# A change to a kernel

A Trainium2 kernel in Tile for eight cores. Each change is traced through the code before it is run; then its result is given, and at the end why.

## The reference

~~~python
import jax, jax.numpy as jnp
from jax import lax
import numpy as np
D_MODEL = 1024
BATCH = 1
SEQ = 512
DEPTH = 1
HEAD_DIM = 64
FOX_HEADS = 8
SWA_Q_HEADS = 8
SWA_KV_HEADS = 2
SWA_GROUP = SWA_Q_HEADS // SWA_KV_HEADS
WINDOW = 128
Q_BLOCK = 128
D_FF = 2816
ROPE_THETA = 10000.0
RMS_EPS = 1e-6
FOX_WIDTH = FOX_HEADS * HEAD_DIM
SWA_Q_WIDTH = SWA_Q_HEADS * HEAD_DIM
SWA_KV_WIDTH = SWA_KV_HEADS * HEAD_DIM
IN_SPLIT_SIZES = (FOX_WIDTH, FOX_WIDTH, FOX_WIDTH, FOX_HEADS, SWA_Q_WIDTH, SWA_KV_WIDTH, SWA_KV_WIDTH, D_MODEL, D_MODEL)
IN_COLS = sum(IN_SPLIT_SIZES)
kernel_name = "hybrid_fox_swa_sink_macaron"
def rms_norm(x, g):
    xf = x.astype(jnp.float32)
    y = xf * lax.rsqrt(jnp.mean(xf * xf, axis=-1, keepdims=True) + RMS_EPS) * g.astype(jnp.float32)
    return y.astype(x.dtype)
def swiglu(h, w_gate, w_up, w_down):
    return (jax.nn.silu(h @ w_gate) * (h @ w_up)) @ w_down
def rope_tables(seq_len, dtype):
    inv_freq = 1.0 / (ROPE_THETA ** (jnp.arange(0, HEAD_DIM, 2, dtype=jnp.float32) / HEAD_DIM))
    ang = jnp.arange(seq_len, dtype=jnp.float32)[:, None] * inv_freq[None, :]
    return jnp.cos(ang).astype(dtype), jnp.sin(ang).astype(dtype)
def apply_rope(x, cos, sin):
    x1, x2 = jnp.split(x, 2, axis=-1)
    c = cos[None, :, None, :]
    s = sin[None, :, None, :]
    return jnp.concatenate([x1 * c - x2 * s, x2 * c + x1 * s], axis=-1)
def fox_attention(q, k, v, log_f):
    B, S, H, dh = q.shape
    nb = S // Q_BLOCK
    scale = dh ** -0.5
    cum = jnp.cumsum(log_f, axis=1).transpose(0, 2, 1)
    qb = q.reshape(B, nb, Q_BLOCK, H, dh).transpose(1, 0, 2, 3, 4)
    cb = cum.reshape(B, H, nb, Q_BLOCK).transpose(2, 0, 1, 3)
    key_pos = jnp.arange(S)
    def block(args):
        i, q_i, c_i = args
        s = jnp.einsum('bqhd,bkhd->bhqk', q_i, k).astype(jnp.float32) * scale
        s = s + (c_i[..., :, None] - cum[:, :, None, :])
        q_pos = i * Q_BLOCK + jnp.arange(Q_BLOCK)
        causal = key_pos[None, :] <= q_pos[:, None]
        s = jnp.where(causal, s, -jnp.inf)
        p = jax.nn.softmax(s, axis=-1).astype(v.dtype)
        return jnp.einsum('bhqk,bkhd->bqhd', p, v)
    out = lax.map(block, (jnp.arange(nb), qb, cb))
    return out.transpose(1, 0, 2, 3, 4).reshape(B, S, H * dh)
def swa_sink_attention(q, k, v, sinks):
    B, S, Hq, dh = q.shape
    nb = S // WINDOW
    scale = dh ** -0.5
    qb = q.reshape(B, nb, WINDOW, SWA_KV_HEADS, SWA_GROUP, dh)
    def band(t):
        tb = t.reshape(B, nb, WINDOW, SWA_KV_HEADS, dh)
        prev = jnp.pad(tb, ((0, 0), (1, 0), (0, 0), (0, 0), (0, 0)))[:, :-1]
        return jnp.concatenate([prev, tb], axis=2)
    kb, vb = band(k), band(v)
    s = jnp.einsum('bnqhgd,bnkhd->bnhgqk', qb, kb).astype(jnp.float32) * scale
    q_off = jnp.arange(WINDOW)[:, None] + WINDOW
    k_off = jnp.arange(2 * WINDOW)[None, :]
    diff = q_off - k_off
    in_window = (diff >= 0) & (diff < WINDOW)
    exists = (jnp.arange(nb)[:, None] * WINDOW + k_off - WINDOW) >= 0
    mask = in_window[None] & exists[:, None, :]
    s = jnp.where(mask[None, :, None, None], s, -jnp.inf)
    sink = jnp.broadcast_to(sinks.astype(jnp.float32).reshape(1, 1, SWA_KV_HEADS, SWA_GROUP, 1, 1), s.shape[:-1] + (1,))
    p = jax.nn.softmax(jnp.concatenate([s, sink], axis=-1), axis=-1)[..., :-1].astype(v.dtype)
    out = jnp.einsum('bnhgqk,bnkhd->bnqhgd', p, vb)
    return out.reshape(B, S, Hq * dh)
def hybrid_mixer(h, w_in, forget_bias, sinks, w_branch_fox, w_branch_swa, w_out, cos, sin):
    B, S, _ = h.shape
    proj = h @ w_in
    cuts = [int(c) for c in np.cumsum(IN_SPLIT_SIZES)[:-1]]
    q_a, k_a, v_a, f_a, q_b, k_b, v_b, gate_a, gate_b = jnp.split(proj, cuts, axis=-1)
    log_f = jax.nn.log_sigmoid(f_a.astype(jnp.float32) + forget_bias.astype(jnp.float32))
    o_a = fox_attention(q_a.reshape(B, S, FOX_HEADS, HEAD_DIM), k_a.reshape(B, S, FOX_HEADS, HEAD_DIM),
                        v_a.reshape(B, S, FOX_HEADS, HEAD_DIM), log_f)
    qr = apply_rope(q_b.reshape(B, S, SWA_Q_HEADS, HEAD_DIM), cos, sin)
    kr = apply_rope(k_b.reshape(B, S, SWA_KV_HEADS, HEAD_DIM), cos, sin)
    o_b = swa_sink_attention(qr, kr, v_b.reshape(B, S, SWA_KV_HEADS, HEAD_DIM), sinks)
    merged = jax.nn.sigmoid(gate_a) * (o_a @ w_branch_fox) + jax.nn.sigmoid(gate_b) * (o_b @ w_branch_swa)
    return merged @ w_out
def setup_float32(seed: int = 0) -> dict:
    key = jax.random.key(0)
    ks = jax.random.split(key, 20)
    f32 = jnp.float32
    def dense(k, fan_in, fan_out):
        return jax.random.normal(k, (DEPTH, fan_in, fan_out), f32) * fan_in ** -0.5
    def gain(k):
        return 1.0 + 0.05 * jax.random.normal(k, (DEPTH, D_MODEL), f32)
    return {
        "x": jax.random.normal(ks[0], (BATCH, SEQ, D_MODEL), f32),
        "ffn1_pre_g": gain(ks[1]),
        "ffn1_post_g": gain(ks[2]),
        "ffn1_w_gate": dense(ks[3], D_MODEL, D_FF),
        "ffn1_w_up": dense(ks[4], D_MODEL, D_FF),
        "ffn1_w_down": dense(ks[5], D_FF, D_MODEL),
        "mix_pre_g": gain(ks[6]),
        "mix_post_g": gain(ks[7]),
        "w_in": dense(ks[8], D_MODEL, IN_COLS),
        "fox_forget_bias": 1.0 + 3.0 * jax.random.uniform(ks[9], (DEPTH, FOX_HEADS), f32),
        "swa_sinks": 0.5 * jax.random.normal(ks[10], (DEPTH, SWA_Q_HEADS), f32),
        "w_branch_fox": dense(ks[11], FOX_WIDTH, D_MODEL),
        "w_branch_swa": dense(ks[12], SWA_Q_WIDTH, D_MODEL),
        "w_out": dense(ks[13], D_MODEL, D_MODEL),
        "ffn2_pre_g": gain(ks[14]),
        "ffn2_post_g": gain(ks[15]),
        "ffn2_w_gate": dense(ks[16], D_MODEL, D_FF),
        "ffn2_w_up": dense(ks[17], D_MODEL, D_FF),
        "ffn2_w_down": dense(ks[18], D_FF, D_MODEL),
    }
def reference_float32(x, ffn1_pre_g, ffn1_post_g, ffn1_w_gate, ffn1_w_up, ffn1_w_down,
              mix_pre_g, mix_post_g, w_in, fox_forget_bias, swa_sinks,
              w_branch_fox, w_branch_swa, w_out,
              ffn2_pre_g, ffn2_post_g, ffn2_w_gate, ffn2_w_up, ffn2_w_down):
    S = x.shape[1]
    cos, sin = rope_tables(S, x.dtype)
    for l in range(DEPTH):
        h = swiglu(rms_norm(x, ffn1_pre_g[l]), ffn1_w_gate[l], ffn1_w_up[l], ffn1_w_down[l])
        x = x + 0.5 * rms_norm(h, ffn1_post_g[l])
        h = hybrid_mixer(rms_norm(x, mix_pre_g[l]), w_in[l], fox_forget_bias[l], swa_sinks[l],
                         w_branch_fox[l], w_branch_swa[l], w_out[l], cos, sin)
        x = x + rms_norm(h, mix_post_g[l])
        h = swiglu(rms_norm(x, ffn2_pre_g[l]), ffn2_w_gate[l], ffn2_w_up[l], ffn2_w_down[l])
        x = x + 0.5 * rms_norm(h, ffn2_post_g[l])
    return x
_drawn_inputs = setup_float32
def setup_float32(seed=0):
    import zlib
    import numpy as np
    out = dict(_drawn_inputs(seed))
    spreads = {}
    factors = {'swa_sinks': 8.0, 'ffn2_post_g': 3.62}
    for name, (base, spread) in spreads.items():
        noise = np.random.default_rng([zlib.crc32(name.encode()), seed]).standard_normal(out[name].shape)
        drawn = base * np.exp(spread * noise) if base else spread * noise
        out[name] = __import__('jax').numpy.asarray(drawn.astype(out[name].dtype))
    for name, factor in factors.items():
        out[name] = (out[name] * factor).astype(out[name].dtype)
    return out
def setup_inputs():
    return {k: jnp.asarray(v).astype(jnp.bfloat16) for k, v in setup_float32(0).items()}
def reference(**inputs):
    out = reference_float32(**{k: v.astype(jnp.float32) for k, v in inputs.items()})
    return jax.tree.map(lambda v: v.astype(jnp.bfloat16), out)
~~~

## The kernel

This version passes the check below. Parts that the changes do not touch are left out, as marked.

~~~python
import numpy as np
from concourse import bass, mybir
ACT = mybir.ActivationFunctionType
ALU = mybir.AluOpType
AX = mybir.AxisListType
BF = mybir.dt.bfloat16
F32 = mybir.dt.float32
CORES = ("core_a", "core_b", "hbm")
P = 128
D, KT = 1024, 8
NQ, T, TO = 4, 128, 16
FF, FP = 352, 384
EPS = 1e-6
def input_shard_spec():
    spec = {}
    for n in ("ffn1", "ffn2"):
        spec[n + "_w_gate"] = (None, None, CORES)
        spec[n + "_w_up"] = (None, None, CORES)
        spec[n + "_w_down"] = (None, CORES, None)
    spec["w_branch_fox"] = (None, None, CORES)
    spec["w_branch_swa"] = (None, None, CORES)
    spec["w_out"] = (None, CORES, None)
# ... lines 23 to 30 left out
class Streams:
    def __init__(self):
        self.live, self.free, self.done, self.n = [], {}, {}, 0
        self.queue, self.held = [], False
        self.slots = {"mm": [0.0] * 4, "sc": [0.0] * 2, "tr": [0.0], "st": [0.0]}
# ... lines 36 to 44 left out
    def spawn(self, gen, t=0.0):
        self.live.append([t, self.n, gen])
        self.n += 1
    def run(self):
        parked = []
        while self.live or parked or self.queue:
            self.live.sort(key=lambda s: (s[0], s[1]))
            if self.queue and not self.held:
                pe = self.free.get("PE", 0.0)
                best = min(self.queue, key=lambda e: (max(pe, e[0][0]), e[1]))
                at = max(pe, best[0][0])
                if not self.live or at <= self.live[0][0]:
                    self.queue.remove(best)
                    best[0][0] = at
                    self.live.insert(0, best[0])
                    self.held = True
            if not self.live:
                raise RuntimeError("streams wait for events nobody sets: %s" % [p[1] for p in parked])
# ... lines 63 to 69 left out
            if kind == "at":
                cur[0] = max(cur[0], what[1])
            elif kind == "spawn":
                self.spawn(what[1], cur[0])
            elif kind == "get":
# ... lines 75 to 77 left out
            elif kind == "put":
# ... lines 79 to 85 left out
            elif kind == "set":
# ... lines 87 to 91 left out
            elif kind == "wait":
# ... lines 93 to 97 left out
            else:
                start = max(cur[0], self.free.get(kind, 0.0))
                self.free[kind] = start + what[1]
                cur[0] = start + what[1] + what[2]
def V(n, c=1.04):
    return ("DVE", 70 + n * c, 170.0)
def A(n):
    return ("ACT", 75 + n * 0.833, 200.0)
def G(n):
    return ("POOL", n, 100.0)
def M(n, cols=T, lat=200.0):
    return ("PE", n * max(29.0, cols / 1.95 + 2.5), lat)
def NET(kb):
    return ("NET", kb * 22.7, 650.0)
def kernel(tc, ins, outs):
    nc = tc.nc
    out = outs[0]
    rope_d = nc.inline_tensor(rope_const())
    E = mybir.EngineType
    with (
        tc.sbuf_pool(name="persist", bufs=1) as per,
        tc.sbuf_pool(name="work", bufs=4) as wk,
        tc.psum_pool(name="ps", bufs=1) as ps,
    ):
        def mm_ps(shape):
            return ps.tile(shape, F32, name="mm", tag="mm", bufs=4)
        def sc_ps(shape, dt=F32):
            return ps.tile(shape, dt, name="sc", tag="sc", bufs=2)
        def tr_ps(shape, dt=BF):
            return ps.tile(shape, dt, name="tr", tag="tr", bufs=1)
        def st_ps(shape, dt=F32):
            return ps.tile(shape, dt, name="st", tag="st", bufs=1)
        Q = range(NQ)
        snd_rs = [per.tile([P, 8, P], BF, name=f"srs{q}") for q in Q]
        rcv_rs = [[per.tile([P, 8, P], BF, name=f"rrs{l}{q}") for q in Q] for l in range(3)]
        snd_ag = [[per.tile([P, P], BF, name=f"sag{l}{q}") for q in Q] for l in range(4)]
        rcv_ag = [[per.tile([P, 8, P], BF, name=f"rag{l}{q}") for q in Q] for l in range(4)]
        snd_o = [per.tile([P, P], BF, name=f"so{q}") for q in Q]
        rcv_o = [per.tile([P, 8, P], BF, name=f"ro{q}") for q in Q]
        shared = [t[:] for l in rcv_rs + rcv_ag for t in l] + [t[:] for t in rcv_o]
        gu = [[per.tile([P, KT, FP], BF, name=f"gu{l}{j}") for j in range(2)] for l in range(2)]
        wd = [per.tile([P, 3, D], BF, name=f"wd{l}") for l in range(2)]
        wp = per.tile([P, KT, 4, P], BF, name="wp")
        wv = per.tile([P, KT, 129], BF, name="wv")
        wb = per.tile([P, 8, P], BF, name="wb")
        wo = per.tile([P, D], BF, name="wo")
# ... lines 144 to 149 stand in the diff
        eps = per.tile([P, 1], F32, name="eps")
        ident = per.tile([P, P], BF, name="ident")
        swap = per.tile([P, P], BF, name="swap")
        ones = per.tile([P, P], BF, name="ones")
        maskc = per.tile([P, P], BF, name="maskc")
        maskpc = per.tile([P, 2 * P], F32, name="maskpc")
        tri = per.tile([P, P], F32, name="tri")
        qf = per.tile([P, 512], BF, name="qf")
        kf = per.tile([P, 512], BF, name="kf")
        qs = per.tile([P, 512], BF, name="qs")
        ks = per.tile([P, 512], BF, name="ks")
        vsb = per.tile([P, 4, P], BF, name="vsb")
        C = per.tile([P, 512], F32, name="C")
        nsk = per.tile([P, 2], F32, name="nsk")
        fbf = per.tile([P, 1], F32, name="fbf")
        gsig = [per.tile([P, 2, T], F32, name=f"gsig{q}") for q in Q]
        xres = [per.tile([P, P], F32, name=f"xres{q}") for q in Q]
        def load_gu(l, eng):
            n = ("ffn1", "ffn2")[l]
            for j, w in enumerate(("_w_gate", "_w_up")):
                for kk in (0, 4):
                    eng.dma_start(
                        out=gu[l][j][:, kk : kk + 4, 0:FF],
                        in_=ins[n + w][0].rearrange("(k p) f -> p k f", p=P)[:, kk : kk + 4, :],
                    )
        def load_wd(l, eng):
# ... lines 176 to 214 stand in the diff
            )
        nc.vector.memset(ident[:], 0.0)
        tri_fill(ident[:], ALU.not_equal, 1.0)
        nc.vector.memset(eps[:], EPS)
        nc.vector.memset(ones[:], 1.0 / D)
        for j in range(2):
            nc.vector.memset(gu[0][j][:, :, FF:FP], 0.0)
        nc.vector.memset(wd[0][96:128, 2, :], 0.0)
        nc.vector.memset(maskc[:], 0.0)
        tri_fill(maskc[:], ALU.is_ge, -1e38)
        nc.vector.memset(maskpc[:], 0.0)
        tri_fill(maskpc[:, 0:P], ALU.is_gt, -1e38, sign=-1)
        tri_fill(maskpc[:, P : 2 * P], ALU.is_ge, -1e38)
        nc.vector.memset(tri[:], -1.0)
        tri_fill(tri[:], ALU.is_ge, 0.0, sign=-1)
        for j in range(2):
            nc.gpsimd.memset(gu[1][j][:, :, FF:FP], 0.0)
        nc.gpsimd.memset(wd[1][96:128, 2, :], 0.0)
        for t in (qf, kf, qs, ks):
            nc.gpsimd.memset(t[64:128, :], 0.0)
        for b in (0, 64):
            nc.gpsimd.tensor_copy(swap[:, b : b + 32], ident[:, b + 32 : b + 64])
# ... lines 237 to 243 stand in the diff
            def a2a(dst, src):
                s = next(sems)
                inc = cc.remote_dma_broadcast_einops(
                    dst[:], src[:], remote_sem=s, rearrange="R p S f -> S p R f"
                )
                cc.wait_inc(s, inc, acquire=[dst[:]])
            def allgather(dst, src):
                s = next(sems)
                inc = cc.remote_dma_broadcast_einops(dst[:], src, remote_sem=s, repeat="R p f -> S p R f")
                cc.wait_inc(s, inc, acquire=[dst[:]])
            def gain(i):
                return gT[:, 8 * i : 8 * i + 8].unsqueeze(2).broadcast_to([P, 8, TO])
            def v3(ap):
# ... lines 257 to 284 stand in the diff
                yield M(1, 48)
                nc.vector.tensor_copy(gT[:, 8:48], g[:, 8:48])
                yield V(40)
                yield ("put", "st")
                for i in (1, 5):
# ... lines 290 to 296 stand in the diff
                yield G(500)
            def agr(l, q):
                ag = rcv_ag[l][q]
# ... lines 300 to 306 stand in the diff
                            pt[:, j, :], gu[l][w][:, k, P * j : P * j + P], rhs(k), start=k == 0, stop=k == KT - 1
                        )
                        if k in (3, 7):
                            yield M(4, lat=0.0)
                return pt
            def ffn(l, q, prio, src, post, nxt):
                tag = f"{l}{q}"
                yield ("wait", f"ag{src}{q}")
                yield ("get", "mm")
                yield ("lock", (prio, q))
# ... lines 317 to 329 stand in the diff
                    yield ("get", "mm")
                    pd = mm_ps([P, 2, T])
                    for e in range(2):
                        m = 2 * i + e
                        for j in range(3):
                            nc.tensor.matmul(
                                pd[:, e, :], wd[l][:, j, m * P : (m + 1) * P], hT[:, j, :], start=j == 0, stop=j == 2
                            )
                    yield M(6, lat=0.0)
# ... lines 339 to 350 stand in the diff
                    nc.scalar.activation(s[:], i[:], f, bias=b, scale=sc)
                    yield A(3 * T)
# ... lines 353 to 359 stand in the diff
                nc.vector.tensor_tensor(hT[:], cs[0][:], pu[:], ALU.mult)
# ... lines 361 to 366 stand in the diff
                yield ("PE", 0.0, 200.0)
                if i % 2:
                    nc.vector.tensor_copy(o, a)
                    yield V(2 * T)
                else:
                    nc.scalar.activation(o, a, ACT.Copy)
                    yield A(2 * T)
                yield ("put", "mm")
                yield ("set", ev)
            def rstd(src, name):
                sq = wk.tile([P, P], BF, name="sq", bufs=4)
                nc.scalar.activation(sq[:], src, ACT.Square)
                yield A(P)
                yield ("get", "st")
                st = st_ps([P, TO])
                for m in range(8):
                    nc.tensor.matmul(st[:], ones[:], sq[:, m * TO : (m + 1) * TO], start=m == 0, stop=m == 7)
                yield M(8, 32)
                r = wk.tile([P, TO], F32, name=name, bufs=4)
                nc.scalar.activation(r[:], st[:], ACT.Ln, bias=eps[:])
                yield A(TO)
                yield ("put", "st")
                nc.scalar.activation(r[:], r[:], ACT.Exp, scale=-0.5)
                yield A(TO)
                return r
            def prenorm(l, q, pre, ev):
                xg = wk.tile([P, P], F32, name="xg")
                nc.vector.tensor_tensor(v3(xg[:]), v3(xres[q][:]), gain(pre), ALU.mult)
                yield ("DVE", 203.0, 0.0)
                r = yield from rstd(xres[q][:], "r2")
                nc.vector.tensor_tensor(v3(snd_ag[l][q][:]), v3(xg[:]), bc(r[:]), ALU.mult)
                yield V(P)
                allgather(rcv_ag[l][q], snd_ag[l][q][:])
                yield NET(32)
                yield ("set", ev)
            def exchange(l, q, rs, post, nxt):
                for i in range(4):
                    yield ("wait", f"{rs}{i}")
# ... lines 405 to 407 left out
                a4 = wk.tile([P, 4, P], BF, name="a4", bufs=3)
                a2 = wk.tile([P, 2, P], BF, name="a2")
                hs = wk.tile([P, P], F32, name="hs")
                hg = wk.tile([P, P], F32, name="hg")
                nc.vector.tensor_tensor(a4[:], r[:, 0:4, :], r[:, 4:8, :], ALU.add)
                yield V(512, 0.52)
                nc.vector.tensor_tensor(a2[:], a4[:, 0:2, :], a4[:, 2:4, :], ALU.add)
                yield V(256, 0.52)
                nc.vector.tensor_tensor(hs[:], a2[:, 0, :], a2[:, 1, :], ALU.add)
                yield V(P)
                nc.vector.tensor_tensor(v3(hg[:]), v3(hs[:]), gain(post), ALU.mult)
                yield ("DVE", 203.0, 0.0)
                r1 = yield from rstd(hs[:], "r1")
                nc.vector.tensor_tensor(v3(hg[:]), v3(hg[:]), bc(r1[:]), ALU.mult)
                yield V(P)
                if nxt is None:
                    yield from final(q, hg)
                    return
                nc.vector.tensor_tensor(xres[q][:], xres[q][:], hg[:], ALU.add)
                yield V(P)
                yield from prenorm(nxt, q, 2 * nxt, f"ag{nxt}{q}")
            def final(q, hg):
                nc.vector.tensor_tensor(snd_ag[3][q][:], xres[q][:], hg[:], ALU.add)
                yield V(P)
                rcv = rcv_ag[3][q]
                allgather(rcv, snd_ag[3][q][:])
# ... lines 434 to 440 stand in the diff
                yield ("DVE", 400.0, 200.0)
# ... lines 442 to 448 stand in the diff
                yield V(512)
                yield ("put", "tr")
                nc.sync.dma_start(out=out[0, T * q : T * q + T, :], in_=ob[:])
# ... lines 452 to 458 stand in the diff
                yield ("DVE", 400.0, 0.0)
                def ptile(i, dst):
                    for k in range(KT):
                        nc.tensor.matmul(dst, wp[:, k, i, :], rhs(k), start=k == 0, stop=k == KT - 1)
                        if k in (3, 7):
                            yield M(4, lat=0.0)
                yield ("get", "mm", 2)
                yield ("get", "sc")
                yield ("lock", (2, q))
                p1 = mm_ps([P, T])
                yield from ptile(1, p1[:])
                yield ("spawn", rope_part(q, p1))
                p0 = mm_ps([P, T])
                yield from ptile(0, p0[:])
                yield ("spawn", qk_part(q, p0))
                pv = sc_ps([P, 129])
                for k in range(KT):
                    nc.tensor.matmul(pv[:], agk[:, k, :], wv[:, k, :], start=k == 0, stop=k == KT - 1)
                    if k in (3, 7):
                        yield M(4, 129, lat=0.0)
                yield ("spawn", v_part(q, pv))
                yield ("unlock",)
                yield ("spawn", attn(q))
                yield ("get", "mm")
                yield ("lock", (2.5, q))
                pg = mm_ps([P, 2, T])
                for i in range(2):
                    yield from ptile(2 + i, pg[:, i, :])
                yield ("unlock",)
                yield ("spawn", gate_part(q, pg))
                yield ("wait", f"ago{q}")
                yield ("get", "mm", 2)
                yield ("lock", (3, q))
                ro = rcv_o[q]
                pa, pb = mm_ps([P, T]), mm_ps([P, T])
                for r in range(8):
                    nc.tensor.matmul(pa[:], wb[0:64, r, :], ro[0:64, r, :], start=r == 0, stop=r == 7)
                    nc.tensor.matmul(pb[:], wb[64:128, r, :], ro[64:128, r, :], start=r == 0, stop=r == 7)
                yield M(9)
# ... lines 498 to 504 stand in the diff
                yield V(T)
                yield ("put", "mm", 2)
                nc.vector.tensor_tensor(mg[:], ma[:], mb[:], ALU.add)
                yield V(T)
                yield ("lock", (3, q))
                for i in range(4):
                    yield ("get", "mm")
                    pt = mm_ps([P, 2, T])
                    for e in range(2):
                        m = 2 * i + e
                        nc.tensor.matmul(pt[:, e, :], wo[:, m * P : (m + 1) * P], mg[:], start=True, stop=True)
                    yield M(2, lat=0.0)
                    yield ("spawn", scatter(i, pt, q, f"rsm{q}{i}"))
                yield ("unlock",)
                yield ("spawn", exchange(1, q, f"rsm{q}", 3, 2))
            def qk_part(q, p0):
                cs = slice(T * q, T * q + T)
                yield ("PE", 0.0, 200.0)
                nc.scalar.activation(qf[0:64, cs], p0[0:64, :], ACT.Copy, scale=0.125)
                yield A(T)
                nc.scalar.activation(kf[0:64, cs], p0[64:128, :], ACT.Copy)
                yield A(T)
                yield ("put", "mm")
                yield ("set", f"qk{q}")
# ... lines 529 to 535 stand in the diff
                nc.vector.tensor_tensor(rc[:], p1[:], rope[:, 0, cs], ALU.mult)
                yield V(T)
                yield ("put", "mm")
                yield ("get", "sc")
                pr = sc_ps([P, T])
                nc.tensor.matmul(pr[:], swap[:], qk[:], start=True, stop=True)
                yield M(1)
                rs = wk.tile([P, T], F32, name="rs", bufs=2)
                nc.vector.tensor_tensor(rs[:], pr[:], rope[:, 1, cs], ALU.mult)
                yield V(T)
                yield ("put", "sc")
                nc.gpsimd.tensor_tensor(rc[:], rc[:], rs[:], ALU.add)
                yield G(430)
                nc.gpsimd.tensor_scalar(qs[0:64, cs], rc[0:64, :], 0.125, None, ALU.mult)
                yield G(300)
                nc.gpsimd.tensor_copy(ks[0:64, cs], rc[64:128, :])
                yield G(300)
                yield ("set", f"rope{q}")
            def v_part(q, pv):
                cs = slice(T * q, T * q + T)
                yield ("PE", 0.0, 200.0)
                z = wk.tile([P, 1], F32, name="z")
                e = wk.tile([P, 1], F32, name="e")
                lf = wk.tile([P, 1], F32, name="lf")
                nc.scalar.activation(e[:], pv[:, 128:129], ACT.Abs, bias=fbf[:])
                yield A(2)
                nc.vector.tensor_scalar(z[:], pv[:, 128:129], fbf[:], 0.0, ALU.add, ALU.min)
                nc.scalar.activation(e[:], e[:], ACT.Exp, scale=-1.0)
                yield A(2)
                nc.scalar.activation(e[:], e[:], ACT.Ln, bias=1.0)
                yield A(2)
                nc.scalar.activation(vsb[:, q, :], pv[:, 0:128], ACT.Copy)
                yield ("ACT", 190.0, 0.0)
                yield ("put", "sc")
                lb = wk.tile([P, P], F32, name="lb", bufs=2)
                nc.vector.tensor_tensor(lf[:], z[:], e[:], ALU.subtract)
                yield V(2)
                nc.vector.tensor_copy(lb[:], lf[:].broadcast_to([P, P]))
                yield V(128)
                yield ("get", "sc")
                cps = sc_ps([P, T])
                nc.tensor.matmul(cps[:], lb[:], tri[:], start=True, stop=True)
                yield M(4)
                if q == 0:
                    nc.vector.tensor_copy(C[:, cs], cps[:])
                else:
                    nc.vector.tensor_scalar(C[:, cs], cps[:], C[:, T * q - 1 : T * q], None, ALU.add)
# ... lines 583 to 588 stand in the diff
                nc.vector.tensor_scalar(g[:], pg[:], -40.0, None, ALU.max)
                yield V(2 * T)
                yield ("put", "mm")
                for f, b, s in ((ACT.Exp, 0.0, -1.0), (ACT.Ln, 1.0, 1.0), (ACT.Exp, 0.0, -1.0)):
                    nc.scalar.activation(g[:], g[:], f, bias=b, scale=s)
                    yield A(2 * T)
            def attn(q):
                for w in (f"qk{q}", f"rope{q}", f"C{q}"):
                    yield ("wait", w)
                qc = slice(P * q, P * q + P)
                nk = P * (q + 1)
                n2 = P if q == 0 else 2 * P
                nb = n2 // P
                k0 = nk - n2
                yield ("get", "sc", 2)
                sf = sc_ps([P, 512])
                nc.tensor.matmul(sf[:, 0:nk], qf[:, qc], kf[:, 0:nk], start=True, stop=False)
                nc.tensor.matmul(sf[:, nk - P : nk], ident[:], maskc[:], start=False, stop=True)
                yield M(1, nk + P, 0.0)
                ssw = sc_ps([P, 2 * P])
                nc.tensor.matmul(ssw[:, 0:n2], qs[:, qc], ks[:, k0:nk], start=True, stop=True)
                yield M(1, n2)
                st = wk.tile([P, 8], F32, name="stt", bufs=4)
                s2 = wk.tile([P, 512], F32, name="s2", bufs=2)
                nc.vector.tensor_tensor_reduce(
                    s2[:, 0:nk], sf[:, 0:nk], C[:, 0:nk], -1.0, 3e38, ALU.add, ALU.min, st[:, 0:1]
                )
                yield V(nk)
                yield ("put", "sc")
                pf = wk.tile([P, 512], BF, name="pf", bufs=2)
                nc.scalar.activation(
                    pf[:, 0:nk], s2[:, 0:nk], ACT.Exp, scale=-1.0, bias=st[:, 0:1], accum_out=st[:, 1:2]
                )
                s3 = wk.tile([P, 2 * P], F32, name="s3", bufs=2)
                nc.vector.tensor_tensor_reduce(
                    s3[:, 0:n2], ssw[:, 0:n2], maskpc[:, 2 * P - n2 :], -1.0, nsk[:, 0:1], ALU.add, ALU.min, st[:, 2:3]
                )
                yield V(n2)
                yield ("put", "sc")
                psw = wk.tile([P, 2 * P], BF, name="psw", bufs=3)
                nc.scalar.activation(
                    psw[:, 0:n2], s3[:, 0:n2], ACT.Exp, scale=-1.0, bias=st[:, 2:3], accum_out=st[:, 3:4]
                )
                yield A(nk)
                yield A(n2)
                nc.scalar.activation(st[:, 4:5], nsk[:, 1:2], ACT.Exp, bias=st[:, 2:3])
                yield A(1)
                yield ("get", "tr")
                tp = tr_ps([P, 768])
                for b in range(q + 1):
                    nc.tensor.transpose(tp[:, b * P : b * P + P], pf[:, b * P : b * P + P], ident[:])
                for b in range(nb):
                    nc.tensor.transpose(tp[:, nk + b * P : nk + b * P + P], psw[:, b * P : b * P + P], ident[:])
                yield M(q + 1 + nb, P)
                pT = wk.tile([P, 768], BF, name="pT", bufs=2)
                nc.vector.tensor_copy(pT[:, 0 : nk + n2], tp[:, 0 : nk + n2])
                yield V(nk + n2, 0.52)
                yield ("put", "tr")
                nc.vector.tensor_scalar(st[:, 3:4], st[:, 3:4], st[:, 4:5], None, ALU.add)
                nc.vector.reciprocal(st[:, 5:6], st[:, 1:2])
                nc.vector.reciprocal(st[:, 6:7], st[:, 3:4])
                yield ("get", "sc")
                po = sc_ps([P, P])
                for b in range(q + 1):
                    nc.tensor.matmul(
                        po[:, 0:64], pT[:, b * P : b * P + P], vsb[:, b, 0:64], start=b == 0, stop=b == q
                    )
                for b in range(nb):
                    nc.tensor.matmul(
                        po[:, 64:128],
                        pT[:, nk + b * P : nk + b * P + P],
                        vsb[:, q + 1 - nb + b, 64:128],
                        start=b == 0,
                        stop=b == nb - 1,
# ... lines 663 to 669 stand in the diff
                yield ("put", "sc")
                yield ("get", "tr")
                ot = tr_ps([P, P])
                nc.tensor.transpose(ot[:], ob[:], ident[:])
                yield M(1, P)
                nc.scalar.activation(snd_o[q][:], ot[:], ACT.Copy)
                yield A(P)
                yield ("put", "tr")
# ... lines 678 to 683 stand in the diff
                S.spawn(mixer(q))
                S.spawn(ffn(1, q, 4, 2, 5, None))
            S.spawn(gains_late())
            S.run()
~~~

## The check

Each version is built for the chip and then run in the instruction-level simulator with its race detector on. The run must end, and the outputs must be finite and agree with the reference within bounds. A version can fail by a data race, a semaphore race, a deadlock, NaN or inf, wrong values, a read of memory that it has not written, or a refusal by the build. The simulator fills memory that was never written with NaN and refuses most reads of bytes that still belong to an earlier tile. Tile gives a tile its slot at its first write; tiles of one tag take their slots in the order in which the code first writes them, while other ready work may be reordered; a deadlock over slots is found when the kernel is built.

## Change 1, to the kernel above

~~~diff
--- before.py
+++ after.py
@@ -144,6 +144,9 @@
         rope = per.tile([P, 2, 512], F32, name="rope")
         gsm = per.tile([48, P], BF, name="gsm")
         gT = per.tile([P, 48], F32, name="gT")
+        x0 = wk.tile([P, D], BF, name="x0", tag="agk", bufs=3)
+        xg0 = wk.tile([P, KT, T], BF, name="xg0", tag="agk", bufs=3)
+        R0 = per.tile([P, T], F32, name="R0")
         xo = [per.tile([32, D], BF, name=f"xo{i}") for i in range(2)]
         fb = per.tile([P, 1], BF, name="fb")
         sk = per.tile([P, 1], BF, name="sk")
@@ -176,39 +179,68 @@
             w = ins[("ffn1", "ffn2")[l] + "_w_down"][0]
             eng.dma_start(out=wd[l][:, 0:2, :], in_=w[0:256, :].rearrange("(k p) f -> p k f", p=P))
             eng.dma_start(out=wd[l][0:96, 2, :], in_=w[256:352, :])
+        own = (1, 2, 3, 0)
+        nc.sync.dma_start(out=x0[:], in_=ins["x"][0, 0:T, :])
+        gains = ("ffn1_pre_g", "ffn1_post_g", "mix_pre_g", "mix_post_g", "ffn2_pre_g", "ffn2_post_g")
+        def load_gain(i, eng):
+            eng.dma_start(out=gsm[8 * i : 8 * i + 8, :], in_=ins[gains[i]][0].rearrange("(k p) -> k p", p=P))
+        load_gain(0, nc.scalar)
         apid = nc.scalar.partition_id()
-        for q in Q:
+        for i, q in enumerate(own):
             nc.scalar.dma_start(
-                out=xo[q // 2][TO * (q % 2) : TO * (q % 2) + TO, :], in_=ins["x"][0, bass.ds(apid * TO + T * q, TO), :]
-            )
-        gains = ("ffn1_pre_g", "ffn1_post_g", "mix_pre_g", "mix_post_g", "ffn2_pre_g", "ffn2_post_g")
-        for i, g in enumerate(gains):
-            (nc.sync if i < 1 else nc.gpsimd).dma_start(
-                out=gsm[8 * i : 8 * i + 8, :], in_=ins[g][0].rearrange("(k p) -> k p", p=P)
+                out=xo[i // 2][TO * (i % 2) : TO * (i % 2) + TO, :], in_=ins["x"][0, bass.ds(apid * TO + T * q, TO), :]
             )
         nc.scalar.preload_act_table_set("natural_log_exp_and_others")
         load_gu(0, nc.sync)
         load_wd(0, nc.sync)
+        for i in range(1, 6):
+            load_gain(i, nc.sync)
         pid = nc.sync.partition_id()
         win = ins["w_in"][0].rearrange("(k p) c -> p k c", p=P)
         grp = pid // 4
-        nc.sync.dma_start(out=wp[:, :, 1, 0:64], in_=win[:, :, bass.ds(pid * 64 + 1544, 64)])
-        nc.sync.dma_start(out=wp[:, :, 1, 64:128], in_=win[:, :, bass.ds(grp * 64 + 2056, 64)])
-        nc.sync.dma_start(out=wp[:, :, 0, 0:64], in_=win[:, :, bass.ds(pid * 64, 64)])
-        nc.sync.dma_start(out=wp[:, :, 0, 64:128], in_=win[:, :, bass.ds(pid * 64 + 512, 64)])
-        nc.sync.dma_start(out=wv[:, :, 0:64], in_=win[:, :, bass.ds(pid * 64 + 1024, 64)])
-        nc.sync.dma_start(out=wv[:, :, 64:128], in_=win[:, :, bass.ds(grp * 64 + 2184, 64)])
-        nc.sync.dma_start(out=wv[:, :, 128:129], in_=win[:, :, bass.ds(pid + 1536, 1)])
-        nc.sync.dma_start(out=fb[:], in_=ins["fox_forget_bias"][0:1, bass.ds(pid, 1)].broadcast_to([P, 1]))
-        nc.sync.dma_start(out=sk[:], in_=ins["swa_sinks"][0:1, bass.ds(pid, 1)].broadcast_to([P, 1]))
-        nc.sync.dma_start(out=rope[:], in_=rope_d[:])
-        nc.sync.dma_start(out=wp[:, :, 2, :], in_=win[:, :, bass.ds(pid * 128 + 2312, 128)])
-        nc.sync.dma_start(out=wp[:, :, 3, :], in_=win[:, :, bass.ds(pid * 128 + 3336, 128)])
-        nc.sync.dma_start(out=wb[0:64, :, :], in_=ins["w_branch_fox"][0].rearrange("(r p) c -> p r c", p=64))
-        nc.sync.dma_start(out=wb[64:128, :, :], in_=ins["w_branch_swa"][0].rearrange("(r p) c -> p r c", p=64))
-        nc.sync.dma_start(out=wo[:], in_=ins["w_out"][0])
-        load_gu(1, nc.sync)
-        load_wd(1, nc.sync)
+        def win_load(dst, start, n):
+            return lambda: nc.sync.dma_start(out=dst, in_=win[:, :, bass.ds(start, n)])
+        def gu_load(l, j, kk):
+            w = ins[("ffn1", "ffn2")[l] + ("_w_gate", "_w_up")[j]][0].rearrange("(k p) f -> p k f", p=P)
+            return lambda: nc.sync.dma_start(out=gu[l][j][:, kk : kk + 4, 0:FF], in_=w[:, kk : kk + 4, :])
+        def wb_load(b, name):
+            return lambda: nc.sync.dma_start(
+                out=wb[b : b + 64, :, :], in_=ins[name][0].rearrange("(r p) c -> p r c", p=64)
+            )
+        def one_load(dst, src):
+            return lambda: nc.sync.dma_start(out=dst, in_=src)
+        groups = {
+            "hT00": (
+                wp[0:1, 0, 1, 0:1],
+                win_load(wp[:, :, 1, 0:64], pid * 64 + 1544, 64),
+                win_load(wp[:, :, 1, 64:128], grp * 64 + 2056, 64),
+                one_load(rope[:], rope_d[:]),
+            ),
+            "hT01": (
+                wp[0:1, 0, 0, 0:1],
+                win_load(wp[:, :, 0, 0:64], pid * 64, 64),
+                win_load(wp[:, :, 0, 64:128], pid * 64 + 512, 64),
+                win_load(wv[:, :, 0:64], pid * 64 + 1024, 64),
+                win_load(wv[:, :, 64:128], grp * 64 + 2184, 64),
+                win_load(wv[:, :, 128:129], pid + 1536, 1),
+                one_load(fb[:], ins["fox_forget_bias"][0:1, bass.ds(pid, 1)].broadcast_to([P, 1])),
+                one_load(sk[:], ins["swa_sinks"][0:1, bass.ds(pid, 1)].broadcast_to([P, 1])),
+            ),
+            "hT02": (
+                wp[0:1, 0, 2, 0:1],
+                win_load(wp[:, :, 2, :], pid * 128 + 2312, 128),
+                win_load(wp[:, :, 3, :], pid * 128 + 3336, 128),
+            ),
+            "hT03": (
+                wb[0:1, 0, 0:1],
+                wb_load(0, "w_branch_fox"),
+                wb_load(64, "w_branch_swa"),
+                one_load(wo[:], ins["w_out"][0]),
+            ),
+            "C0": (gu[1][0][0:1, 0, 0:1], gu_load(1, 0, 0), gu_load(1, 0, 4)),
+            "C1": (gu[1][1][0:1, 0, 0:1], gu_load(1, 1, 0), gu_load(1, 1, 4)),
+            "C2": (wd[1][0:1, 0, 0:1], lambda: load_wd(1, nc.sync)),
+        }
         def tri_fill(t, keep_op, fill, base=0, sign=1):
             nc.gpsimd.affine_select(
                 out=t, in_=t, pattern=[[-sign, P]], compare_op=keep_op, fill=fill, base=base, channel_multiplier=sign
@@ -237,7 +269,7 @@
             nc.gpsimd.tensor_copy(swap[:, b + 32 : b + 64], ident[:, b : b + 32])
         with (
             tc.collective(replica_groups=[list(range(8))], shared_outs=shared, sems=32) as cc,
-            tc.manual_schedule(engines={E.PE, E.DVE, E.Activation, E.Pool}),
+            tc.manual_schedule(engines={E.PE, E.DVE, E.Activation, E.Pool, E.SP}),
         ):
             sems = iter(cc.sems)
             S = Streams()
@@ -257,28 +289,63 @@
                 return ap.rearrange("p (m t) -> p m t", t=TO)
             def bc(r):
                 return r.unsqueeze(1).broadcast_to([P, 8, TO])
-            def start():
+            def let_go(ev, src):
+                dst, *loads = groups[ev]
+                nc.gpsimd.tensor_copy(dst, src)
+                for load in loads:
+                    load()
+            def start0():
                 yield ("at", 2700.0)
                 yield ("get", "st")
                 yield ("get", "tr")
                 g = st_ps([P, 8], BF)
                 nc.tensor.transpose(g[:], gsm[0:8, :], ident[0:8, 0:8])
-                yield M(1, 8)
                 nc.vector.tensor_copy(gT[:, 0:8], g[:])
-                yield V(8)
+                tp = tr_ps([P, KT, T])
+                for k in range(KT):
+                    nc.tensor.transpose(tp[:, k, :], x0[:, k * P : (k + 1) * P], ident[:])
+                    if k % 4 == 3:
+                        yield M(4, 220)
+                        h = slice(k - 3, k + 1)
+                        gb = gT[:, h].unsqueeze(2).broadcast_to([P, 4, T])
+                        nc.vector.tensor_tensor(xg0[:, h, :], tp[:, h, :], gb, ALU.mult)
+                        yield ("DVE", 600.0, 0.0)
                 yield ("put", "st")
+                yield ("set", "ag00")
+                sq = wk.tile([P, KT, T], BF, name="agk", tag="agk", bufs=3)
+                yield ("at", 5300.0)
+                for k in (0, 4):
+                    nc.scalar.activation(sq[:, k : k + 4, :], tp[:, k : k + 4, :], ACT.Square)
+                    yield A(512)
+                yield ("put", "tr")
+                yield ("get", "st")
+                st = st_ps([P, T])
+                for k in range(KT):
+                    nc.tensor.matmul(st[:], ones[:], sq[:, k, :], start=k == 0, stop=k == 7)
+                yield M(8)
+                nc.scalar.activation(R0[:], st[:], ACT.Ln, bias=eps[:])
+                yield A(T)
+                yield ("put", "st")
+                nc.scalar.activation(R0[:], R0[:], ACT.Exp, scale=-0.5)
+                yield A(T)
+                yield ("set", "R0")
+            def start():
+                yield ("at", 5000.0)
+                yield ("get", "tr")
                 for i in range(2):
                     tp = tr_ps([P, KT, 32])
                     for k in range(KT):
                         nc.tensor.transpose(tp[:, k, :], xo[i][:, k * P : (k + 1) * P], ident[0:32, 0:32])
                     yield M(8, 64)
-                    for q in (2 * i, 2 * i + 1):
-                        nc.vector.tensor_copy(v3(xres[q][:]), tp[:, :, TO * (q % 2) : TO * (q % 2) + TO])
+                    for j in range(2):
+                        q = own[2 * i + j]
+                        nc.vector.tensor_copy(v3(xres[q][:]), tp[:, :, TO * j : TO * j + TO])
                         yield V(P)
-                        yield ("spawn", prenorm(0, q, 0, f"ag0{q}"))
+                        if q:
+                            yield ("spawn", prenorm(0, q, 0, f"ag0{q}"))
                 yield ("put", "tr")
             def gains_late():
-                yield ("at", 13000.0)
+                yield ("at", 11500.0)
                 yield ("get", "st")
                 g = st_ps([P, 48], BF)
                 nc.tensor.transpose(g[:], gsm[:], ident[0:48, 0:48])
@@ -290,7 +357,7 @@
                     c = gT[:, 8 * i : 8 * i + 8]
                     nc.vector.tensor_scalar(c, c, 0.5, None, ALU.mult)
                     yield V(8)
-                yield ("at", 16000.0)
+                yield ("wait", "hT02")
                 nc.gpsimd.tensor_scalar(nsk[:, 0:1], sk[:], -1.0, None, ALU.mult)
                 nc.gpsimd.tensor_copy(nsk[:, 1:2], sk[:])
                 nc.gpsimd.tensor_copy(fbf[:], fb[:])
@@ -300,7 +367,7 @@
                 return lambda k: ag[:, :, k * TO : (k + 1) * TO]
             def tiles3(l, w, q, src):
                 pt = mm_ps([P, 3, T])
-                rhs = agr(src, q)
+                rhs = agr(src, q) if (l, q) != (0, 0) else lambda k: xg0[:, k, :]
                 for j in range(3):
                     for k in range(KT):
                         nc.tensor.matmul(
@@ -317,13 +384,13 @@
                 pg = yield from tiles3(l, 0, q, src)
                 yield ("unlock",)
                 cs = []
-                yield ("spawn", silu_part(pg, cs))
+                yield ("spawn", silu_part(pg, cs, (l, q) == (0, 0)))
                 yield ("get", "mm")
                 yield ("lock", (prio, q))
                 pu = yield from tiles3(l, 1, q, src)
                 yield ("unlock",)
                 hT = wk.tile([P, 3, T], BF, name="hT", bufs=3)
-                yield ("spawn", up_part(pu, cs, hT, "hT" + tag))
+                yield ("spawn", up_part(pu, cs, hT, "hT" + tag, (l, q) == (0, 0)))
                 yield ("wait", "hT" + tag)
                 yield ("lock", (prio, q))
                 for i in range(4):
@@ -339,12 +406,17 @@
                     yield ("spawn", scatter(i, pd, q, f"rs{l}{q}{i}"))
                 yield ("unlock",)
                 yield ("spawn", exchange(2 * l, q, f"rs{l}{q}", post, nxt))
-            def silu_part(pg, cs):
+            R0b = R0[:].unsqueeze(1).broadcast_to([P, 3, T])
+            def silu_part(pg, cs, scale):
                 c = wk.tile([P, 3, T], F32, name="c", bufs=3)
                 s = wk.tile([P, 3, T], F32, name="s", bufs=3)
                 cs += [c, s]
                 yield ("PE", 0.0, 200.0)
-                nc.vector.tensor_scalar(c[:], pg[:], -40.0, None, ALU.max)
+                if scale:
+                    yield ("wait", "R0")
+                    nc.vector.tensor_tensor(c[:], pg[:], R0b, ALU.mult)
+                    yield V(3 * T)
+                nc.vector.tensor_scalar(c[:], c[:] if scale else pg[:], -40.0, None, ALU.max)
                 yield V(3 * T)
                 yield ("put", "mm")
                 for i, f, b, sc in ((c, ACT.Exp, 0.0, -1.0), (s, ACT.Ln, 1.0, 1.0), (s, ACT.Exp, 0.0, -1.0)):
@@ -353,7 +425,14 @@
                 nc.gpsimd.tensor_tensor(c[:], c[:], s[:], ALU.mult)
                 yield G(1100)
                 cs.append(1)
-            def up_part(pu, cs, hT, ev):
+            def up_part(pu, cs, hT, ev, scale):
+                if scale:
+                    yield ("wait", "R0")
+                    us = wk.tile([P, 3, T], F32, name="us", bufs=1)
+                    yield ("PE", 0.0, 200.0)
+                    nc.vector.tensor_tensor(us[:], pu[:], R0b, ALU.mult)
+                    yield V(3 * T)
+                    pu = us
                 while len(cs) < 3:
                     yield ("PE", 0.0, 100.0)
                 yield ("PE", 0.0, 200.0)
@@ -361,6 +440,8 @@
                 yield V(3 * T)
                 yield ("put", "mm")
                 yield ("set", ev)
+                if ev in groups:
+                    let_go(ev, hT[0:1, 0, 0:1])
             def scatter(i, pt, q, ev):
                 o = snd_rs[q][:, :, 2 * TO * i : 2 * TO * (i + 1)].rearrange("p s (m t) -> p s m t", t=TO)
                 a = pt[:].rearrange("p m (s t) -> p s m t", t=TO)
@@ -434,7 +515,7 @@
                 yield NET(32)
                 yield ("get", "tr")
                 tp = tr_ps([P, D])
-                rk = wk.tile([P, 8, T], BF, name="agk", bufs=2)
+                rk = wk.tile([P, 8, T], BF, name="agk", tag="agk", bufs=3)
                 nc.vector.tensor_copy(
                     rk[:].rearrange("p k (r t) -> p r k t", t=TO), rcv[:].rearrange("p r (k t) -> p r k t", t=TO)
                 )
@@ -442,7 +523,7 @@
                 for m in range(8):
                     nc.tensor.transpose(tp[:, m * P : (m + 1) * P], rk[:, m, :], ident[:])
                 yield M(8)
-                ob = wk.tile([P, D], BF, name="ot", bufs=2)
+                ob = wk.tile([P, D], BF, name="ot", tag="agk", bufs=3)
                 nc.vector.tensor_copy(ob[:, 0:512], tp[:, 0:512])
                 yield V(512)
                 nc.vector.tensor_copy(ob[:, 512:], tp[:, 512:])
@@ -452,7 +533,7 @@
             def mixer(q):
                 yield ("wait", f"ag1{q}")
                 ag, rhs = rcv_ag[1][q], agr(1, q)
-                agk = wk.tile([P, KT, T], BF, name="agk", bufs=2)
+                agk = wk.tile([P, KT, T], BF, name="agk", tag="agk", bufs=3)
                 nc.vector.tensor_copy(
                     agk[:].rearrange("p k (r t) -> p r k t", t=TO), ag[:].rearrange("p r (k t) -> p r k t", t=TO)
                 )
@@ -498,7 +579,7 @@
                 yield ("unlock",)
                 ma = wk.tile([P, T], F32, name="ma", bufs=2)
                 mb = wk.tile([P, T], F32, name="mb", bufs=2)
-                mg = wk.tile([P, T], BF, name="mg")
+                mg = wk.tile([P, T], BF, name="mg", bufs=2)
                 nc.vector.tensor_tensor(ma[:], pa[:], gsig[q][:, 0, :], ALU.mult)
                 yield ("DVE", 203.0, 0.0)
                 nc.vector.tensor_tensor(mb[:], pb[:], gsig[q][:, 1, :], ALU.mult)
@@ -529,7 +610,7 @@
             def rope_part(q, p1):
                 cs = slice(T * q, T * q + T)
                 yield ("PE", 0.0, 200.0)
-                qk = wk.tile([P, T], BF, name="qk")
+                qk = wk.tile([P, T], BF, name="qk", bufs=2)
                 nc.scalar.activation(qk[:], p1[:], ACT.Copy)
                 yield A(T)
                 rc = wk.tile([P, T], F32, name="rc", bufs=2)
@@ -583,6 +664,8 @@
                 yield V(T)
                 yield ("put", "sc")
                 yield ("set", f"C{q}")
+                if f"C{q}" in groups:
+                    let_go(f"C{q}", C[0:1, T * q : T * q + 1])
             def gate_part(q, pg):
                 g = gsig[q]
                 yield ("PE", 0.0, 200.0)
@@ -663,7 +746,7 @@
                     )
                 yield ("DVE", 300.0, 0.0)
                 yield M(q + 1 + nb, 64)
-                ob = wk.tile([P, P], BF, name="ob")
+                ob = wk.tile([P, P], BF, name="ob", bufs=2)
                 nc.vector.tensor_scalar(ob[:, 0:64], po[:, 0:64], st[:, 5:6], None, ALU.mult)
                 nc.vector.tensor_scalar(ob[:, 64:128], po[:, 64:128], st[:, 6:7], None, ALU.mult)
                 yield V(200)
@@ -678,6 +761,7 @@
                 allgather(rcv_o[q], snd_o[q][:])
                 yield NET(32)
                 yield ("set", f"ago{q}")
+            S.spawn(start0())
             S.spawn(start())
             for q in Q:
                 S.spawn(ffn(0, q, 1, 0, 1, 1))
~~~

### Trace

1. The hunks in order.
 - Tiles: `x0`, `xg0` take tag `agk` (3 slots, 2048 B each); `R0` is 512 B.
 - Loads: chunk 0 of x goes whole to `x0`. `own = (1, 2, 3, 0)` reorders `xo`. Gains are split between queues. Most later weights move into `groups`.
 - Schedule: `E.SP` joins the manual engines.
 - `let_go`, `start0` are new (PSUM tags `st`, `tr`). `start` skips `prenorm` for q=0.
 - `gains_late`: moves to 11500 and then waits on `hT02`.
 - `tiles3`, `silu_part`, `up_part`: chunk 0 uses `xg0`, then scales by `R0`; `us` is new.
 - `final`, `mixer`: `rk`, `ob`, `agk` share tag `agk`. `mg`, `qk`, attention's `ob` fall to 2 buffers.
 - `v_part`: releases groups at C0, C1, C2.

2. Is the chunk 0 algebra right? `x0` holds token t on partition t. Transpose k gives `tp[:, k, :]` = x[t, 128k+p]. `gT[:, 0:8]` comes from `gsm[0:8, :]`, whose row k is g[128k+p], so `gT[p,k]` matches. k=3 writes `h` = 0..3 and k=7 writes 4..7; both halves come before `("set", "ag00")`. `sq` squares the ungained `tp`, and `ones` is 1/1024, so `st[p,t]` is the mean square on every partition. `R0` = exp(-0.5 ln(mean+eps)). The gate and up products are linear in x, so `pg * R0b` and `pu * R0b` equal the projections of the normalized row. The clamp at -40 follows the scaling. Token order agrees with the gathered form r*16+t, which is plain t. This closes.

3. Are the operands legal? `tp[:, h, :]` is PSUM bf16 and `gb` is SBUF: one PSUM tensor input, which the Trainium skill's PSUM page allows. `c`, `us` likewise take one PSUM input each. `tp` is 8*128*2 = 2048 B, one bank. Its transposes have unit step and even runs, the case in which that page says each element lands at its own address. All Pool copies in `let_go` are SBUF to SBUF, [1,1] to [1,1]. Legal.

4. Does the `tr` bank collide? PE writes k=4..7 while DVE reads 0..3 in one bank, and ACT later reads what DVE read. Tile orders two engines on one bank of the same tensor, so the overlap intended for speed is serialized. `g` is in the `st` bank. Closed by that dependency tracking.

5. Does `own` map consistently? i=0..3 writes q=1 to `xo[0][0:16]`, q=2 to `xo[0][16:32]`, q=3 to `xo[1][0:16]`, q=0 to `xo[1][16:32]`. `start` reads `own[2*i+j]` at column `TO*j`. The last trip gives q=0 at columns 16:32 of the transposed `xo[1]`. All four `xres` are written; only q=0 skips `prenorm`. `snd_ag[0][0]` is then never touched and `rcv_ag[0][0]` is only named in `shared`: `tiles3`, its only reader, now uses `xg0`. Exchanges use 31 semaphores: ag0 3, ag1 to ag3 12, output gathers 4, a2a 12. 31 fits in 32. Whether the collective demands a write of every shared output is not shown.

6. Does tag `agk` deadlock? First writes run: `x0` (DMA), `xg0`, `sq`, four mixer `agk`, then `rk`, `ob` per final. Mixer 0 takes `x0`'s slot, whose transposes were emitted in `start0`. Mixer 1 takes `sq`'s, last read by the `st` matmuls of `start0`. Mixer 2 takes `xg0`'s, last read by `tiles3` of ffn(0,0). Mixer 3 needs mixer 0's slot, last read in the `pv` loop, well before. In `final`, `rk` is written holding `tr` and `ob` follows its transposes, so at most two are needed at a time, with the out DMA draining older ones. No cycle.

7. Do the PSUM streams deadlock? `start0` holds `st` and `tr`, puts `st`, later puts `tr`, and only then asks for `st` again. `start` asks only for `tr`. `rstd` holds `st` and asks for nothing. `silu_part` and `up_part` hold `mm` while waiting for `R0`, whose chain needs no `mm`. No cycle. Two generators may wait on `R0`, and ffn(0,2) plus `gains_late` on `hT02`; the wait bookkeeping is left out, so multiple waiters cannot be confirmed from a line, though `done` keeps set events.

8. Does the delayed load really follow its trigger, and does it overwrite the marker? `let_go` writes one element on Pool, for instance `wp[0:1, 0, 1, 0:1]`, and the first DMA covers it, so Tile sees a write after write and the DMA waits. Later loads follow on the SP in issue order. For C0 the first load covers kk=0, containing the marker. For `wd[1]` the marker is in `wd[:, 0:2]`. `hT03` covers `wb[0:64]` first. No marker survives. The padding FF:FP and rows 96:128 of `wd[1]` keep their memsets.

9. Are loads emitted before their readers? Tile sees dependencies only in trace order, so a reader traced first would meet unwritten bytes. Model times: the `R0` chain starts at 5300 and ends near 8 us; `hT00` follows near 12. Remaining chunks each need 48 matmuls of 68 ns, about 3.3 us, plus down projections of 1.6 us: `hT01` near 19, `hT02` near 23, `hT03` near 27. `ag10` needs down, four scatters, an all-to-all, `exchange`, `prenorm` and a gather: near 28. `mixer(0)` therefore reads `wp[..,1]`, `wp[..,0]`, `wv` after `hT00`, `hT01`, and the gate columns after `hT02`. `wb` and `wo` wait for `ago0`, past attention. The exact NET charge of the all-to-all is left out; the margin is several microseconds.

10. `gains_late` reads `sk`, `fb` after `hT02`, and they are released right after `hT01`, whose lock key (1,1) precedes (1,2) and whose gather starts first. It writes `fbf` near 24, before `v_part(0)` reads it. `gT[:, 8:48]` is written from 11500, before `gain(1)` in `exchange(0, 0)`. All five other gain loads are emitted at the top. Closed.

11. `gu[1]`, `wd[1]`: ffn(1,0) needs `ag20`, which follows C0 by attention, a gather, the output projection, an all-to-all, two norms and another gather, some 15 us. C1 and C2 come from mixers one and two chunks later, at roughly 5 to 6 us apart. The gate weights of C0 are safe; up needs C1; down needs C2 and comes 5 us later still. A margin remains, but it is the slimmest.

12. Do reduced buffers bite? `mg`, `qk` and attention's `ob` with 2 slots fail only if three chunks hold one alive together. `mg` lives from its add to its last `wo` matmul, around 1 to 2 us, while gathers for successive chunks are spaced wider. `qk` dies at the `swap` matmul; `ob` at its transpose. In `ob`'s case a chunk waiting for `tr` with two others ahead would be needed, which the spacing of mixers argues against. Possible but unlikely.

13. Space: `agk` +2048, `ot` -4096, `R0` +512, `us` +1536, `mg`, `qk`, `ob` -512 each: net -1536 B. It fits.

14. Weighing: no certain fault appears. The riskiest new accesses are `ffn(1, 0)`'s reads of `wd[1]` and `gu[1][1]`, closed by the dependency `ag20` <- exchange <- `ago0` <- attention, which leaves C1 and C2 time to release their loads first. Next are the two-slot tags. A pass is the likely result; a read of unwritten memory or a slot deadlock would be the likeliest failures.

Verdict before the run: it passes the check (chance of passing: 78 in 100).

### Result

The version passed the check.

## Why change 1 passed

A near version gave wrong values:

~~~text
AssertionError: relative error 4.358606e-01 > 2e-2
assert 0.43586064685793985 < 0.02
~~~

From that version to this one:

~~~diff
--- before.py
+++ after.py
@@ -329,4 +329,5 @@
                 nc.scalar.activation(R0[:], R0[:], ACT.Exp, scale=-0.5)
                 yield A(T)
+                yield ("set", "R0")
             def start():
                 yield ("at", 5000.0)
@@ -413,4 +414,5 @@
                 yield ("PE", 0.0, 200.0)
                 if scale:
+                    yield ("wait", "R0")
                     nc.vector.tensor_tensor(c[:], pg[:], R0b, ALU.mult)
                     yield V(3 * T)
@@ -426,4 +428,5 @@
             def up_part(pu, cs, hT, ev, scale):
                 if scale:
+                    yield ("wait", "R0")
                     us = wk.tile([P, 3, T], F32, name="us", bufs=1)
                     yield ("PE", 0.0, 200.0)
~~~

The place most easily broken is the read of `R0`. Chunk 0 now goes through `tiles3` unnormalized, and `("set", "ag00")` starts it before `start0` has formed the scale. The rule comes from the code and the settled Tile behaviour: an event only decides when a generator emits its instructions, and Tile orders a reader behind a writer only if the writer was emitted first.

By the model's charges, `ag00` is set near 5.2 us. 24 gate matmuls of 68 ns, the `st` matmuls and `start`'s first transposes on PE, plus 200 ns, put the gate read near 7.9 us. The chain to the last `Exp` is charged to about 8.2 us, so without a wait the gate's `c[:], pg[:], R0b` is likely emitted too early. `yield ("wait", "R0")` in `silu_part` and `up_part`, with `("set", "R0")` after that `Exp`, puts both reads after both writes.

The near version differs only in these three lines, and its message is `relative error 4.358606e-01 > 2e-2`. Chunk 0 was scaled by something other than the finished `R0`. Whether the up read was also early, the message does not say; the gate read is the likely one. A read before the `Ln` too would have been a read of memory not written, another failure, so the wrong values show that it held the `Ln`'s output.

On a chip. No chip run of this version is shown, and a pass in the simulator leaves that open.

The trace in hindsight. Step 2 proves the algebra but never asks whether the scaling is emitted after `R0` is complete; step 7 treats the `R0` wait only as a deadlock risk. Step 9 states the deciding rule, "Tile sees dependencies only in trace order", yet applies it to weight loads alone, so step 14 ranks `wd[1]` riskiest and misses the access that the near version broke.

Step 9's "`hT00` follows near 12" is low: two DVE passes, three activations and the Pool product after 8.2 us reach 12.5, and the final product 13.3 before contention. The recount of 31 semaphores and of -1536 B holds.

Steps 9 to 12 rested on guessed times, step 7 on left-out event code. Step 14 calls the reads of `wd[1]` and `gu[1][1]` "closed by the dependency", but that chain runs through C0 alone: no printed event puts C1 or C2 before `ag20`, so only step 11's time margin stood behind it. The pass settles the simulated schedule's load order, two-slot tags and multiple waiters.

To carry over. When a change applies a factor after a matmul and another generator computes that factor, check that its last in-place write is emitted before every reader, as an event set after that write and awaited by the readers ensures, because Tile cannot order a reader behind a write emitted later.
